# A change to a kernel

A Trainium2 kernel in raw Bass. Each change is traced through the code before it is run; then its result is given, and at the end why.

## The inputs

From the reference program:

~~~python
D_MODEL = 1024
BATCH = 1
SEQ = 1024
DEPTH = 1
HEAD_A = 64
N_HEADS_A = 8
C_A = N_HEADS_A * HEAD_A
R_DECAY = 64
R_ICLR = 64
R_VRES = 32
GN_EPS = HEAD_A * 1e-5
C_B = 512
CONV_W = 3
C_C = 512
POOL_WINDOWS = (2, 4, 8, 16)
N_POOL_GROUPS = 4
G_C = C_C // N_POOL_GROUPS
N_BRANCH = 3
BRANCH_W = 512
NORM_EPS = 1e-6
N_RWKV_IN = 4 * C_A + R_DECAY + R_ICLR
N_CONV_IN = 4 * C_B
N_POOL_IN = 2 * C_C
N_GATE_IN = N_BRANCH * D_MODEL
N_IN = N_RWKV_IN + N_CONV_IN + N_POOL_IN + N_GATE_IN
N_META = 16
CHUNK = 64
META_PAD = (-N_META) % CHUNK
N_FGROUPS = 4
FGROUP_DIM = 128
F_WIDTH = N_FGROUPS * FGROUP_DIM
N_HEADS = 8
HEAD_DK = 128
HEAD_DV = 128
QK_WIDTH = N_HEADS * HEAD_DK
V_WIDTH = N_HEADS * HEAD_DV
QKV_WIDTH = 2 * QK_WIDTH + V_WIDTH
CONV_K = 5
SPLIT_SIZES = (F_WIDTH, QKV_WIDTH, V_WIDTH, 4 * N_HEADS, D_MODEL, D_MODEL)
IN_WIDTH = sum(SPLIT_SIZES)
N_GROUPS = 8
EXPERTS_PER_GROUP = 8
N_EXPERTS = N_GROUPS * EXPERTS_PER_GROUP
TOP_K = 2
D_EXPERT = 256
def setup_inputs(seed=0):
    out = dict(first_inputs(seed))
    for name, value in second_inputs(seed + 1).items():
        if name != "x":
            out[name + "_2"] = value
    return out
def setup_inputs(seed=0):
    import zlib
    import numpy as np
    out = dict(_drawn_inputs(seed))
    spreads = {}
    factors = {'rwkv_w_up': 8.0,
     'rwkv_a0': 3.107,
     'rwkv_gn_b': 4.422,
     'a_log_bwd_2': 2.744,
     'out_norm_g_2': 3.628,
     'b_router_group_2': 17.89,
     'b_router_expert_2': 23.167}
    for name, (base, spread) in spreads.items():
        noise = np.random.default_rng([zlib.crc32(name.encode()), seed]).standard_normal(out[name].shape)
        drawn = base * np.exp(spread * noise) if base else spread * noise
        out[name] = jnp.asarray(drawn.astype(out[name].dtype))
    for name, factor in factors.items():
        out[name] = (out[name] * factor).astype(out[name].dtype)
    return out
~~~

## The kernel

This version passes the check below. Parts that the changes do not touch are left out, as marked.

~~~python
from contextlib import ExitStack, nullcontext
import numpy as np
import concourse.bass as bass
from concourse import mybir
F32 = mybir.dt.float32
I32 = mybir.dt.int32
F32R = mybir.dt.float32r
ALU = mybir.AluOpType
ACT = mybir.ActivationFunctionType
AX = mybir.AxisListType
ds = bass.ds
P = 128
# ... lines 13 to 19 left out
CT = C_BR // P
# ... lines 21 to 26 left out
GATE_AT = POOL_AT + N_POOL_IN
RC = 64
# ... lines 29 to 42 left out
HD = 2 * HEADS
# ... lines 44 to 49 left out
BT = 64
# ... lines 51 to 71 left out
class Plan:
    def __init__(self, sem, keys):
        self.sem, self.keys, self.n = sem, keys, len(keys)
        self.value = {k: i + 2 for i, k in enumerate(keys)}
# ... lines 76 to 89 left out
class Beside:
    def __init__(self, program):
        self.program = program
        self.place = next(program)
    def upto(self, place):
        while self.place is not None and self.place <= place:
            self.place = next(self.program, None)
# ... lines 97 to 112 left out
class Projection:
    def __init__(self, nc, ctx, name, kept, n_tok, w, dst):
# ... lines 115 to 128 left out
        self.next = 0
# ... lines 130 to 139 left out
class Stretch:
    def __init__(self, stream, turns, *ranges):
# ... lines 142 to 149 left out
        self.base = stream.next
        stream.next += turns * self.per
    def bank_in(self, st):
        bank = st.ps("tile_bank", [P, 2, len(self.pcs), 512])
# ... lines 154 to 163 left out
    def load(self, sp, i, u, width=P, column=None):
        s = self.place(u)
        sp.wait_ge(self.w_split, self.number(i, u) + 1)
        at = self.column_of(i, u, width) if column is None else slice(column, column + width)
        sp.dma_start(self.w_sb[:, s, :, 0:width], self.w[:, :, at]).then_inc(self.w_ld[s], 16)
# ... lines 169 to 176 left out
    def product(self, pe, i, u, width=P, between=None):
        s = self.place(u)
        pe.wait_ge(self.w_split, self.number(i, u) + 3)
        pe.wait_ge(self.evac, self.number(i, u) + 1)
        for n, (a, m) in enumerate(self.pcs):
            for k in range(KT):
                for z, (w_, h_) in enumerate(((self.w_hi, self.h_hi), (self.w_hi, self.h_lo), (self.w_lo, self.h_hi))):
                    last = pe.matmul(self.psum(s, n)[:width, 0:m], w_[:, s, k, 0:width], h_[:, k, a:a + m],
                                     start=(k == 0 and z == 0), stop=(k == KT - 1 and z == 2))
            if between and n < len(self.pcs) - 1:
                between(n)
        last.then_inc(self.mm_done, 1)
    def slices(self, pe, i, u):
# ... lines 190 to 192 left out
        for n, (a, m) in enumerate(self.pcs):
            for k in range(KT):
                for z, (w_, h_) in enumerate(((self.w_hi, self.h_hi), (self.w_hi, self.h_lo), (self.w_lo, self.h_hi))):
# ... lines 196 to 199 left out
                yield
    def share(self, j, turns):
        return range(self.per * j // turns, self.per * (j + 1) // turns)
    def store(self, act, i, u, width=P, func=ACT.Copy):
# ... lines 204 to 206 left out
        for n, (a, m) in enumerate(self.pcs):
# ... lines 208 to 211 left out
    def end_store(self, act):
        for s, q in enumerate(self.stored):
            act.wait_ge(q, 16 * ((self.base + self.turns * self.per + 1 - s) // 2) + 16)
def norm_project(nc, name, src, n_tok, rows, gain, stream, stretches, ident_d, rms_d):
    n_tiles = n_tok // rows
    h_hi, h_lo = stream.h_hi, stream.h_lo
    with ExitStack() as ctx:
# ... lines 219 to 222 left out
        XS, AHEAD = 4, 3
# ... lines 224 to 229 left out
        bank = st.ps("bank", [P, 8, 512])
# ... lines 231 to 241 left out
        for tiles, _, _ in stretches:
# ... lines 243 to 250 left out
        first, first_width, _ = stretches[0]
# ... lines 252 to 319 left out
        def _(pe):
# ... lines 321 to 330 left out
            each_tile(pe, lambda tiles, i, u, width, after: tiles.product(pe, i, u, width))
def conv_branch(nc, pT, conv_w, ybT, tiles):
    with ExitStack() as ctx:
# ... lines 334 to 361 left out
        def _(pe):
            for u in range(tiles.per):
                tiles.product(pe, 0, u)
# ... lines 365 to 406 left out
def pool_branch(nc, pT, pool_w, pool_scale, inv_cnt_d, ycT, tiles):
    with ExitStack() as ctx:
# ... lines 409 to 456 left out
        def _(dve):
# ... lines 458 to 467 left out
            for g, win in enumerate(POOL_WINDOWS):
# ... lines 469 to 472 left out
                while k < win:
# ... lines 474 to 485 left out
        def _(pe):
            for g in range(G):
                for n in range(tiles.per * g // (G - 1), tiles.per * (g + 1) // (G - 1) if g < G - 1 else tiles.per):
                    tiles.product(pe, 0, n)
# ... lines 490 to 496 left out
def rwkv_prepare(nc, pT, prm, blockones_d, chunk_mask_d, ar_d, bk_d, v_d, wc_d, bonus_d, sz_d, tiles):
    columns, mu_lora, w_up, a_up = prm
    with ExitStack() as ctx:
# ... lines 500 to 605 left out
        def _(pe):
            with pe.Fori(0, CT) as j:
                tiles.product(pe, j, 0)
# ... lines 609 to 618 left out
                for u in range(1, 3):
                    tiles.product(pe, j, u)
                for m in range(2):
# ... lines 622 to 625 left out
                    if m == 0:
                        tiles.product(pe, j, 3)
                for u in range(4, tiles.per):
                    tiles.product(pe, j, u)
# ... lines 630 to 687 left out
def rwkv_scan(nc, ar_d, bk_d, v_d, wc_d, masks_d, yT_d, tiles):
    NP = CT
    ROUNDS = 5
    SLOTS = 4
    HERE = NP // 2
    assert tiles.per == RCH and len(tiles.pcs) == 2
    with ExitStack() as ctx:
        st = Stage(nc, ctx, "scan")
        masks = st.sb("masks", [P, 4, RC])
        ar = st.sb("ar", [P, SLOTS, NP, 2, RC])
        bk = st.sb("bk", [P, SLOTS, NP, 2, RC])
        vb = st.sb("v", [P, SLOTS, NP, RC])
        wc = st.sb("wc", [P, NP, RCH])
        S = st.sb("S", [P, 2, NP, RC])
        gb = st.sb("gb", [P, 2, NP, 2, RC])
        gk = st.sb("gk", [P, 2, NP, 2, RC])
        nt0 = st.sb("nt0", [P, NP, RC])
        tok = st.sb("tok", [P, 2, NP, 2, RC])
        vt = st.sb("v_by_tokens", [P, 2, NP, RC])
        gv = st.sb("gv", [P, 2, NP, RC])
        pp = st.sb("p", [P, 2, NP, RC])
        nn = st.sb("powers", [P, 2, NP, 2, RC])
        nti = st.sb("nt_and_one", [P, 2, HERE, RC])
        rhs = st.sb("rhs", [P, NP, RC])
        U = st.sb("U", [P, NP, RC])
        yo = st.sb("y", [P, 2, NP, RC])
        bank = st.ps("bank", [P, 8, 512])
        TILE_B, A_B, B_B, R_B = 0, 2, 4, 6
        tiles.psum = lambda s, n: bank[:, TILE_B + n, :]
        cst = st.sem("consts_loaded")
        ld = st.sems("chunk_loaded", SLOTS)
        zero = st.sem("zeroed")
        stored = st.sems("y_stored")
        rounds = range(1, ROUNDS + 1)
        sides = range(2)
        pairs = (slice(0, HERE), slice(HERE, NP))
        order = [("gb",), ("nT",), ("tok",), ("gk",), ("NT", 1), ("v",), ("NT", 2), ("gv",), ("P", 1)]
        for r in rounds[2:]:
            order += [("NT", r), ("P", r - 1)]
        order += [("P", ROUNDS)]
        on_one_side = (("NT", 1), ("gv",), ("P", ROUNDS))
        pe = Plan(st.sem("pe_straight"), order)
        px = Plan(st.sem("pe_crossed"), [key for key in order if key not in on_one_side])
        dv_keys = []
        for key in order:
            if key[0] in ("gb", "nT", "gk"):
                dv_keys += [(*key, x) for x in sides] + ([("p0",)] if key[0] == "nT" else [])
            elif key[0] == "P" or (key[0] == "NT" and key[1] > 1):
                dv_keys.append(key)
        ac_keys = []
        for key in order:
            if key[0] in ("tok", "v"):
                ac_keys += [(*key, x) for x in sides]
            elif key not in (("gb",), ("nT",), ("gk",), ("P", ROUNDS)):
                ac_keys.append(key)
        dv = Plan(st.sem("dve_prepared"), dv_keys)
        ac = Plan(st.sem("act_prepared"), ac_keys)
        go = Plan(st.sem("pool_prepared"), [("NT", r) for r in rounds[:-1]])
        pr = Plan(st.sem("pe_recurred"), [("rhs",), ("U",), ("dS",), ("Y",)])
        qr = Plan(st.sem("pe_recurred_crossed"), [("rhs",), ("dS",), ("Y",)])
        dr = Plan(st.sem("dve_recurred"), [("rhs", 0), ("rhs", 1), ("sum", 0), ("sum", 1), ("S",), ("Y",)])
        ar_ = Plan(st.sem("act_recurred"), [("U",), ("Y",)])
        block = ctx.enter_context(nc.Block())
        N_LD = 3
        half = [slice(RC * x, RC * x + RC) for x in range(2)]
        heads = [(p, h) for p in range(NP) for h in half]
        away = lambda p, h: h if p < HERE else half[1 - half.index(h)]
        here = lambda p, h: h
        spot_of_powers = lambda r: away if r % 2 else here
        UP_STRICT, UP, LOW_STRICT, EYE = range(4)
        def region(b, at, n, w):
            return bank[:, b, at:at + n * w].rearrange("p (a t) -> p a t", t=w)
        @block.sync
        def _(sp):
            sp.dma_start(masks[:, :, :], masks_d).then_inc(cst, 16)
            sp.dma_start(wc[:, :, :], wc_d.rearrange("(p c) n -> c p n", c=P)).then_inc(cst, 16)
            ar_v = ar_d.rearrange("(p c) n w -> c n p w", c=P)
            bk_v = bk_d.rearrange("(p c) n w -> c n p w", c=P)
            v_v = v_d.rearrange("(p c) (n t) -> c n p t", c=P, t=RC)
            def load(c):
                q = c % SLOTS
                for dst, src in ((ar, ar_v), (bk, bk_v)):
                    sp.dma_start(dst[:, q, :, :, :].rearrange("c p w t -> c p (w t)"),
                                 src[:, c:c + 1, :, :].rearrange("c n p w -> c (n p) w")).then_inc(ld[q], 16)
                sp.dma_start(vb[:, q, :, :], v_v[:, c:c + 1, :, :].rearrange("c n p t -> c (n p) t")).then_inc(ld[q], 16)
            for c in range(SLOTS):
                load(c)
            for c in range(RCH):
                tiles.load(sp, 0, c + 1)
                if c + SLOTS < RCH:
                    pr.wait_turn(sp, c + 1)
                    qr.wait_turn(sp, c + 1)
                    load(c + SLOTS)
        @block.tensor
        def _(t):
            for plan in (pe, px, pr, qr):
                plan.begin(t)
            t.wait_ge(cst, 32)
# ... lines 786 to 801 stand in the diff
                x = key[0]
                a = lambda w: (lambda h, p: ar[h, q, p, w, :])
                b = lambda w: (lambda h, p: bk[h, q, p, w, :])
                both = lambda h, p: ar[h, q, p, :, :].rearrange("c w t -> c (w t)")
                eye = lambda h, p: masks[h, EYE, :]
                if x == "gb":
                    t.wait_ge(ld[q], 16 * N_LD * (c // SLOTS) + 16 * N_LD)
                    if c:
                        ac.wait(t, c - 1, "NT", ROUNDS)
                        dv.wait(t, c - 1, "NT", ROUNDS)
                    last, last_x = products(A_B, 0, 2 * RC, here, away, (b(0), both))
                elif x == "nT":
                    dv.wait_turn(t, c)
                    last, last_x = products(B_B, 0, RC, here, away, (a(0), b(0)))
                elif x == "tok":
                    dv.wait(t, c, "gb", 1)
                    for m in range(2):
                        last, last_x = products(A_B, m * NP * RC // 2, RC, here, away, (b(m), eye))
                elif x == "gk":
                    dv.wait(t, c, "nT", 1)
                    last, last_x = products(B_B, 0, 2 * RC, here, away, (b(1), both))
                elif x == "v":
                    dv.wait(t, c, "gk", 1)
                    last, last_x = products(B_B, 0, RC, here, away, (lambda h, p: vb[h, q, p, :], eye))
                elif x == "gv":
                    ac.wait(t, c, "v", 1)
                    _, last = products(B_B, 0, RC, away, away, (lambda h, p: gk[h, s, p, 0, :], lambda h, p: vt[h, s, p, :]))
                elif x == "NT":
                    r = key[1]
                    o = (r + 1) % 2
                    if r == 1:
                        dv.wait(t, c, "p0")
                        ac.wait(t, c, "tok", 1)
                        n, nt = (lambda h, p: gb[h, s, p, 0, :]), (lambda h, p: nt0[h, p, :])
                        i, to = away, away
                    else:
                        ac.wait(t, c, "NT", r - 1)
                        if r > 2:
# ... lines 840 to 853 stand in the diff
                        dv.wait(t, c, "p0")
                        ac.wait(t, c, "gv")
                    else:
                        dv.wait(t, c, "P", r - 1)
                        ac.wait(t, c, "P", r - 1)
                    ac.wait(t, c, "NT", r)
                    if r < ROUNDS:
                        go.wait(t, c, "NT", r)
                    else:
                        dv.wait(t, c, "NT", r)
                    nt = lambda h, p: nn[h, r % 2, p, 1, :] if p < HERE or r == ROUNDS else nti[h, r % 2, p - HERE, :]
                    i = spot_of_powers(r)
                    to = spot_of_powers(r + 1) if r < ROUNDS else i
                    last, last_x = products(B_B, 0, RC, i, to, (nt, lambda h, p: pp[h, s, p, :]))
                    if r == ROUNDS:
                        last = last_x
                pe.step(last, *key)
                if key not in on_one_side:
                    px.step(last_x, *key)
            def recur(c, x):
                s, q = c % 2, c % SLOTS
                S_ = lambda h, p: S[h, s, p, :]
                U_ = lambda h, p: U[h, p, :]
                a = lambda w: (lambda h, p: ar[h, q, p, w, :])
                tk = lambda m: (lambda h, p: tok[h, s, p, m, :])
                v_ = lambda h, p: vt[h, s, p, :]
                inner = ((U_, lambda h, p: gb[h, s, p, 1, :]), (v_, lambda h, p: gk[h, s, p, 1, :]))
                if x == "rhs":
                    dr.wait_turn(t, c)
                    ar_.wait_turn(t, c)
                    last, last_x = products(R_B, 0, RC, here, away, (a(0), S_))
                elif x == "U":
                    dv.wait(t, c, "P", ROUNDS)
                    dr.wait(t, c, "rhs", 1)
                    _, last = products(R_B, 0, RC, away, away, (lambda h, p: pp[h, s, p, :], lambda h, p: rhs[h, p, :]))
                elif x == "dS":
                    ar_.wait(t, c, "U")
                    last, last_x = products(R_B, 0, RC, away, here, (tk(0), U_), (tk(1), v_))
# ... lines 892 to 902 stand in the diff
            for key in order[:-1]:
                prepare(0, key)
            recur(0, "rhs")
            prepare(0, order[-1])
            for c in range(RCH):
                slices = tiles.slices(t, 0, c)
                more = iter(order if c + 1 < RCH else ())
                def upto(*key):
                    for k in more:
                        prepare(c + 1, k)
                        if k == key:
                            return
                def fill(n):
                    for _ in range(n):
                        next(slices, None)
                upto("gb")
                fill(1)
                recur(c, "U")
                upto("nT")
                fill(1)
                recur(c, "dS")
                upto("tok")
                fill(1)
                upto("gk")
                recur(c, "Y")
                fill(1)
                upto("NT", 1)
                fill(1)
                upto("v")
                for r in rounds[1:]:
                    upto("NT", r)
                    fill(1)
                    upto("P", r - 1)
                    fill(2 if r > 2 else 1)
                fill(2)
                if c + 1 < RCH:
                    recur(c + 1, "rhs")
                upto("P", ROUNDS)
                fill(16)
        @block.vector
        def _(v):
            dv.begin(v)
            dr.begin(v)
            v.memset(S[:, 0, :, :], 0.0).then_inc(zero, 1)
            v.wait_ge(cst, 32)
            spread = lambda m, n: masks[:, m, :].unsqueeze(1).broadcast_to([P, n, RC])
            ups = masks[:, UP_STRICT:UP + 1, :].rearrange("c w t -> c (w t)").unsqueeze(1).broadcast_to([P, HERE, P])
            def prepare(c, key):
                s = c % 2
                x, *w = key
                if x in ("gb", "gk"):
                    z, = w
                    b, g = (A_B, gb) if x == "gb" else (B_B, gk)
                    if key == ("gb", 0) and c >= 2:
                        pr.wait_turn(v, c - 1)
                        qr.wait_turn(v, c - 1)
                    (px if z else pe).wait(v, c, x)
                    dv.step(v.tensor_tensor(g[:, s, pairs[z], :, :].rearrange("c p w t -> c p (w t)"), region(b + z, 0, HERE, 2 * RC), ups, ALU.mult), *key)
                elif x == "nT":
                    z, = w
                    (px if z else pe).wait(v, c, x)
                    dv.step(v.tensor_tensor(nt0[:, pairs[z], :], region(B_B + z, 0, HERE, RC), spread(LOW_STRICT, HERE), ALU.mult), *key)
                elif x == "p0":
                    dv.wait(v, c, "gb", 1)
                    dv.step(v.tensor_tensor(pp[:, s, :, :], gb[:, s, :, 0, :], spread(EYE, NP), ALU.add), x)
                elif x == "NT":
                    r, = w
                    px.wait(v, c, *key)
                    if r > 2:
                        go.wait(v, c, "NT", r - 2)
                    if r < ROUNDS:
                        to, of = nn[:, r % 2, pairs[1], :, :].rearrange("p a x t -> p (a x t)"), bank[:, A_B + 1, 0:2 * HERE * RC]
                    else:
                        to, of = nn[:, r % 2, pairs[1], 1, :], region(A_B + 1, 0, HERE, RC)
                    dv.step(v.tensor_copy(to, of), *key)
                else:
                    r, = w
                    some = pairs[0] if r < ROUNDS else slice(0, NP)
                    pe.wait(v, c, *key)
                    dv.step(v.tensor_tensor(pp[:, s, some, :], pp[:, s, some, :], region(B_B, 0, some.stop, RC), ALU.add), *key)
            def recur(c, x):
                s = c % 2
                if x == "rhs":
                    ac.wait(v, c, "gv")
                    for z, done in enumerate((pr, qr)):
                        done.wait(v, c, "rhs")
                        dr.step(v.tensor_tensor(rhs[:, pairs[z], :], region(R_B + z, 0, HERE, RC), gv[:, s, pairs[z], :], ALU.add), "rhs", z)
                elif x == "dS":
                    for z, done in enumerate((pr, qr)):
                        done.wait(v, c, "dS")
                        dr.step(v.tensor_tensor(S[:, 1 - s, pairs[z], :], S[:, s, pairs[z], :], region(R_B + z, 0, HERE, RC), ALU.add), "sum", z)
                    dr.wait(v, c, "sum", 1)
                    dr.step(v.tensor_tensor(S[:, 1 - s, :, :], S[:, 1 - s, :, :], wc[:, :, c:c + 1].broadcast_to([P, NP, RC]), ALU.mult), "S")
                else:
                    ar_.wait(v, c, "Y")
                    qr.wait(v, c, "Y")
                    dr.step(v.tensor_tensor(yo[:, s, pairs[1], :], yo[:, s, pairs[1], :], region(R_B + 1, 0, HERE, RC), ALU.add), "Y")
# ... lines 1000 to 1022 left out
        def _(a):
# ... lines 1024 to 1027 left out
            def prepare(c, key):
                s = c % 2
                x, *w = key
                if x == "tok":
# ... lines 1032 to 1036 left out
                    ac.step(a.activation(tok[:, s, pairs[z], :, :].rearrange("p a m t -> p m a t"),
                                         bank[:, A_B + z, 0:2 * HERE * RC].rearrange("p (m a t) -> p m a t", m=2, t=RC), ACT.Copy), *key)
                elif x == "v":
                    z, = w
                    (px if z else pe).wait(a, c, x)
                    ac.step(a.activation(vt[:, s, pairs[z], :], region(B_B + z, 0, HERE, RC), ACT.Copy), *key)
                elif x == "gv":
                    pe.wait(a, c, x)
                    ac.step(a.activation(gv[:, s, :, :], region(B_B, 0, NP, RC), ACT.Copy), x)
                elif x == "NT":
                    r, = w
                    pe.wait(a, c, *key)
                    if r == 1:
                        go.wait_turn(a, c)
                        to, of = nn[:, 1, :, :, :].rearrange("p a x t -> p (a x t)"), bank[:, A_B, 0:2 * NP * RC]
                    elif r < ROUNDS:
                        to, of = nn[:, r % 2, pairs[0], :, :].rearrange("p a x t -> p (a x t)"), bank[:, A_B, 0:2 * HERE * RC]
                    else:
                        to, of = nn[:, r % 2, pairs[0], 1, :], region(A_B, 0, HERE, RC)
                    ac.step(a.activation(to, of, ACT.Copy), *key)
                else:
                    px.wait(a, c, *key)
                    ac.step(a.activation(pp[:, s, pairs[1], :], region(B_B + 1, 0, HERE, RC), ACT.Copy), *key)
# ... lines 1060 to 1065 left out
            for c in range(RCH):
# ... lines 1067 to 1073 left out
                ar_.step(a.activation(U[:, :, :], region(R_B, 0, NP, RC), ACT.Copy), "U")
# ... lines 1075 to 1078 left out
                ar_.step(a.activation(yo[:, c % 2, :, :], region(R_B, 0, NP, RC), ACT.Copy), "Y")
# ... lines 1080 to 1086 left out
        def _(g):
            go.begin(g)
            g.wait_ge(cst, 32)
            for c in range(RCH):
                for r in rounds[:-1]:
# ... lines 1092 to 1099 left out
                    go.step(g.tensor_tensor(nti[:, r % 2, :, :], nn[:, r % 2, pairs[1], 1, :],
                                            masks[:, EYE, :].unsqueeze(1).broadcast_to([P, HERE, RC]), ALU.add), "NT", r)
def rwkv_finish(nc, yT_d, bonus_d, sz_d, gn_w, gn_b, blockmean_d, gn_eps_d, yaT, tiles):
    with ExitStack() as ctx:
# ... lines 1104 to 1145 left out
        def _(pe):
# ... lines 1147 to 1161 left out
            tiles.product(pe, 0, 0)
# ... lines 1163 to 1166 left out
            tiles.product(pe, 0, 1)
# ... lines 1168 to 1231 left out
def gate_merge_out(nc, name, n_tok, rows, branches, gates, w_out, post_gain, resid_in, resid_out, neghalf_d, copy=None, router=None):
# ... lines 1233 to 1237 left out
    with ExitStack() as ctx:
# ... lines 1239 to 1266 left out
        gain = st.sb("gain", [P, D]) if post_gain is not None else None
        if router:
            assert post_gain is None and max(kts) == KT and n_tok >= D
# ... lines 1270 to 1298 left out
        bank = st.ps("bank", [P, 8, 512])
# ... lines 1300 to 1350 left out
        def units(eng, step, first=True, opened=None, behind_first=None, spare=None):
            last = KT // 2 - 1
            for n in range(NB):
# ... lines 1354 to 1367 left out
                ks = list(beside_branch[n])
# ... lines 1369 to 1376 left out
        def _(sp):
# ... lines 1378 to 1384 left out
            def load_consts():
                if copy:
                    sp.dma_start(*copy).then_inc(copied, 16)
                if post_gain is not None:
# ... lines 1389 to 1413 left out
        def _(pe):
            pe.sem_inc(prod, 2)
            def multiply(unit, behind):
# ... lines 1417 to 1420 left out
                for c, (a, w) in enumerate(pcs):
                    for k in range(kts[n]):
                        for z, (w_, y_) in enumerate(((wb_hi, y_hi), (wb_hi, y_lo), (wb_lo, y_hi))):
# ... lines 1424 to 1428 left out
            def out_product(i, s):
                pe.wait_ge(staged, 2 * i + s + 3)
                pe.wait_ge(o_rdy, 2 * i + s + 1)
                for c in range(2):
                    for k in range(KT):
                        if c == 0:
                            wait_w_out(pe, k + 1)
                        for z, (m_, w_) in enumerate(((stg_hi, wo_hi), (stg_hi, wo_lo), (stg_lo, wo_hi))):
# ... lines 1437 to 1480 left out
        def _(act):
# ... lines 1482 to 1533 left out
            if not router:
                with act.Fori(0, turns) as i:
                    for s in range(2):
                        if post_gain is not None:
# ... lines 1538 to 1558 left out
        def _(pool):
# ... lines 1560 to 1571 left out
            if post_gain is not None:
# ... lines 1573 to 1585 left out
        def _(dve):
# ... lines 1587 to 1590 left out
            def split_unit(n, i, s):
                at = number(n, i, s)
                k = kts[n]
                dve.wait_ge(wb_ld[s], pair_loads(n, i))
                dve.wait_ge(prod, at + 1)
                dve.tensor_copy(wb_hi[:, s, 0:k, :], wb[:, s, 0:k, :]).then_inc(wb_hi_rdy, 1)
                dve.wait_ge(wb_hi_rdy, at + 1)
                dve.tensor_tensor(wb_lo[:, s, 0:k, :], wb[:, s, 0:k, :], wb_hi[:, s, 0:k, :].bitcast(F32), ALU.subtract).then_inc(wb_split, 1)
            def gate_unit(unit, behind):
                n, i, s = unit
                at = number(*unit)
                if behind:
                    split_unit(*behind)
                dve.wait_ge(prod, at + 3)
                dve.wait_ge(sig, at + 1)
                total = lambda a, w: mT[:, ds(2 * i + s, 1), a:a + w].rearrange("p a t -> p (a t)")
                for q, (a, w) in enumerate(pcs):
                    ins = dve.tensor_tensor(tmp[:, a:a + w] if n else total(a, w), gate[:, s, a:a + w], bank[:, 4 * s + q, 0:w], ALU.mult)
                ins.then_inc(used, 1)
                if n:
                    dve.wait_ge(used, at + 3)
# ... lines 1612 to 1638 left out
            def stage(i, s):
                at = mT[:, :, ds(i * (2 * rows) + s * rows, rows)]
                dve.tensor_copy(stg_hi[:, s, :, :], at).then_inc(stg_hi_rdy, 1)
                dve.wait_ge(stg_hi_rdy, 2 * i + s + 1)
                dve.tensor_tensor(stg_lo[:, s, :, :], at, stg_hi[:, s, :, :].bitcast(F32), ALU.subtract).then_inc(staged, 1)
# ... lines 1644 to 1647 left out
            if post_gain is not None:
                dve.wait_ge(gain_ld, 16)
            def finish(i, s):
# ... lines 1651 to 1653 left out
                if post_gain is None:
# ... lines 1655 to 1709 left out
def heads_qkv(nc, p2T, taps_d, ones_d, eps_d, qT_d, kT_d, vT_d, tiles):
    with ExitStack() as ctx:
# ... lines 1712 to 1730 left out
        bank = st.ps("bank", [P, 2, 512])
# ... lines 1732 to 1795 left out
        def _(t):
            pp.begin(t)
            t.wait_ge(ones_rdy, 1)
            with t.Fori(0, HEADS // PER) as g:
                for u in range(PER):
# ... lines 1801 to 1812 left out
                    for n in range(TPH - 1):
                        tiles.product(t, g, TPH * u + n)
                    head_sums((0, 1))
                    tiles.product(t, g, TPH * u + TPH - 1, between=lambda c: head_sums((2 * c + 2, 2 * c + 3)))
# ... lines 1817 to 1830 left out
        def _(a_):
# ... lines 1832 to 1834 left out
            def roots(h):
                for j, (q, c) in enumerate(sums):
# ... lines 1837 to 1870 left out
def fourier_and_decays(nc, p2T, chan_d, fold_d, yfT, alog_d, dtb_d, dirs_d, chunk_mask_d, ident_d, gc_d, tot_d, etot_d, sc_d):
    with ExitStack() as ctx:
# ... lines 1873 to 1902 left out
        bank = st.ps("bank", [P, 8, 512])
# ... lines 1904 to 1960 left out
        def _(t):
# ... lines 1962 to 1985 left out
            for g in range(G):
# ... lines 1987 to 1989 left out
                if g == 1:
                    t.wait_ge(ld, 16 * 9)
                    for n, (src, q) in enumerate(((gc, (dv, 9)), (b, (ac, 1)))):
                        t.wait_ge(*q)
                        for c in range(NCH):
                            at = n * (NCH * HD) + c * HD
                            last = t.transpose(bank[:ROWS, D_B, at:at + HD], src[:, c * ROWS:(c + 1) * ROWS], ident[:HD, :HD])
# ... lines 1997 to 2107 left out
def delta_scan(nc, p2T, qT_d, kT_d, vT_d, gc_d, etot_d, sc_d, dmask_d, strict_d, ident_d, eye_d, gout_d, ydT):
    R, N, H = ROWS, LEN, HEADS
    CA = 64
    ROUNDS = 5
# ... lines 2112 to 2114 left out
    with ExitStack() as ctx:
# ... lines 2116 to 2140 left out
        S = st.sb("S", [P, 2, 2, P])
# ... lines 2142 to 2150 left out
        bank = st.ps("bank", [P, 8, 512])
        U_B, DS_B, O_B, NT_B, P_B, A_B = 0, 1, 2, (3, 4), (5, 6), 7
# ... lines 2153 to 2177 left out
        a_place = {("v", 0): 2, ("v", 1): 3, ("v", 2): 4, ("k", 0): 5, ("k", 1): 6, ("k", 2): 7,
                   ("diff", 0): 2, ("clamp", 0): 3, ("diff", 1): 4, ("clamp", 1): 5,
                   **{key: 11 + i for i, key in enumerate(FILLS)}, **{("T", u): 18 + u for u in range(TU)}}
        d_place = {"square": 1, "ms": 2, "rstd": 2, ("y", 0): 8, ("y", 1): 9, ("y", 2): 10}
        pe_order = [("n", f) for f in range(NF)]
        for i, w in enumerate(powers):
# ... lines 2184 to 2222 left out
        def slot(w, g):
            return bank[:, A_B, 0:GROUPS[g][1] * w].rearrange("p (c w) -> p c w", w=w)
        def cs(g):
            return slice(GROUPS[g][0], GROUPS[g][0] + GROUPS[g][1])
        def chunks(g):
            return enumerate(range(GROUPS[g][0], GROUPS[g][0] + GROUPS[g][1]))
# ... lines 2229 to 2307 left out
        def _(t):
# ... lines 2309 to 2312 left out
            def prepare(h):
                s = h % 3
                for x, src in (("v", vT[:, :]), ("k", kT[:, s, :])):
                    for g in range(NG):
                        yield a_place[x, g]
# ... lines 2318 to 2325 left out
                        for j, c in chunks(g):
                            last = t.transpose(bank[:R, A_B, j * P:(j + 1) * P], src[:, tk(c)], ident[:, :])
                        pa.step(last, x, g)
                for i, (x, g) in enumerate(FILLS):
                    yield a_place[x, g]
# ... lines 2331 to 2337 left out
                    for j, c in chunks(g):
                        last = t.matmul(bank[:R, A_B, j * R:(j + 1) * R], src[:, tk(c)], kT[:, s, tk(c)], start=True, stop=True)
                    pa.step(last, x, g)
                for u in range(TU):
                    yield a_place["T", u]
# ... lines 2343 to 2346 left out
                    for j, (d, c) in enumerate(t_mats(u)):
                        last = t.transpose(bank[:R, A_B, j * R:(j + 1) * R], dd[:, d, c, :], ident[:R, :R])
                    pa.step(last, "T", u)
            def invert(h):
                s = h % 2
                nt = lambda r, d, c, p: nt0[p, s, d, c, p] if r == 0 else nn[p, r % 2, d * NCH + c, 1, :]
                n = lambda r, d, c, p: nn[p, r % 2, d * NCH + c, 0, :]
                other = lambda p: part[1 - part.index(p)]
                def straight(b, at, lhsT, rhs):
                    for p in part:
                        last = t.matmul(bank[p, b, at * CA:(at + 1) * CA], lhsT(p), rhs(p), start=True, stop=True)
                    return last
                def crossed(b, at, lhsT, rhs):
                    for p in part:
                        last = t.matmul(bank[other(p), b, at * CA:(at + 1) * CA], lhsT(p), rhs(p), start=True, stop=True)
                    return last
                eye_of = lambda p: ident[p, p]
                for f in range(NF):
                    yield b_place["n", f]
# ... lines 2366 to 2371 left out
                    for j in range(len(fill[f])):
                        d, c = fill[f][j]
                        last = straight(fill_bank[f], j, lambda p: nt(0, d, c, p), eye_of)
                        if f < 2 and j < len(cross[f]):
                            last_x = crossed((NT_B[1], P_B[1])[f], j, lambda p: nt(0, 1, cross[f][j], p), eye_of)
                    pb.step(last, "n", f)
                    if f < 2:
                        px.step(last_x, "n", f)
                def product(i):
                    r, u = powers[i]
                    yield b_place["P", r, u]
                    ab.wait(t, h, "NT", r, u)
                    gx.wait(t, h, "nti", r, u)
                    if i:
                        vb.wait(t, h, "P", *powers[i - 1])
                        vx.wait(t, h, "P", *powers[i - 1])
                    if r == 1:
                        gb.wait(t, h, "pc", 2 if u == NU - 1 else 0)
                    for j, c in enumerate(unit(u)):
                        last = straight(P_B[0], j, lambda p: nt(r, 0, c, p), lambda p: pc[p, c, :])
                        last_x = crossed(P_B[1], j, lambda p: nti[p, c, :], lambda p: pc[p, NCH + c, :])
                    pb.step(last, "P", r, u)
                    px.step(last_x, "P", r, u)
                for i, (r, u) in enumerate(powers):
                    yield b_place["NT", r, u]
# ... lines 2397 to 2402 left out
                    for j, c in enumerate(unit(u)):
                        if r < ROUNDS:
                            straight(NT_B[0], 2 * j, lambda p: nt(r - 1, 0, c, p), lambda p: n(r - 1, 0, c, p))
                            crossed(NT_B[1], 2 * j, lambda p: nt(r - 1, 1, c, p), lambda p: n(r - 1, 1, c, p))
                        at = 2 * j + 1 if r < ROUNDS else j
                        last = straight(NT_B[0], at, lambda p: n(r - 1, 0, c, p), lambda p: nt(r - 1, 0, c, p))
                        last_x = crossed(NT_B[1], at, lambda p: n(r - 1, 1, c, p), lambda p: nt(r - 1, 1, c, p))
                    pb.step(last, "NT", r, u)
                    px.step(last_x, "NT", r, u)
                    if i:
                        yield from product(i - 1)
                yield from product(len(powers) - 1)
                for g in halves:
                    yield b_place["pt", g]
                    vb.wait(t, h, "P", *powers[-1])
                    vx.wait(t, h, "P", *powers[-1])
                    for j, c in enumerate(hc(g)):
# ... lines 2420 to 2423 left out
                for g in halves:
                    yield b_place["ym", g]
                    for j, c in enumerate(hc(g)):
                        for d in dirs:
                            to, of = part[d], part[1 - d]
                            last = t.matmul(bank[to, P_B[g], j * CA:(j + 1) * CA], nt0[of, s, d, c, to], pc[of, d * NCH + c, :], start=True, stop=True)
                    px.step(last, "ym", g)
                for g in halves:
                    yield b_place["w", g]
                    ab.wait(t, h, "pt", g)
                    vb.wait(t, h, "ym", g)
                    for j, c in enumerate(hc(g)):
# ... lines 2436 to 2477 left out
            def finish(h):
                for g in range(NG):
                    yield d_place["y", g]
# ... lines 2481 to 2489 left out
                    for j, c in chunks(g):
                        last = t.transpose(bank[:, A_B, j * R:(j + 1) * R], o[:, h % 2, c, :], ident[:R, :R])
# ... lines 2492 to 2494 left out
        def _(v):
# ... lines 2496 to 2501 left out
            def prepare(h):
                s = h % 2
                for d in dirs:
                    yield a_place["diff", d]
# ... lines 2506 to 2511 left out
                    yield a_place["clamp", d]
# ... lines 2513 to 2515 left out
                for x, g in FILLS:
                    yield a_place[x, g]
                    for d in dirs:
                        to = nt0[:R, s, d, cs(g), 0:R] if x == "kk" else dd[:, d, cs(g), :]
                        ga.wait(v, h, "strict", d)
                        pa.wait(v, h, x, g)
                        va.step(v.tensor_tensor(to, to, slot(R, g)[:R], ALU.mult), x, g, d)
            def invert(h):
                s, s4 = h % 2, h % 4
                wide = lambda k: eye[:, :].unsqueeze(1).broadcast_to([P, k, CA])
                for z in range(2):
                    yield b_place["n", z]
# ... lines 2528 to 2533 left out
                for r, u in powers:
                    yield b_place["P", r, u]
# ... lines 2536 to 2542 left out
                for g in halves:
                    yield b_place["ym", g]
                    px.wait(v, h, "ym", g)
                    vb.step(v.tensor_copy(ym[:, hs(g), :], blocks(P_B[g], NCH // 2)), "ym", g)
                for g in halves:
                    yield b_place["w", g]
                    if h >= 2:
                        pr.wait_turn(v, h - 1)
                    for d in dirs:
                        to, of = rows[d], rows[1 - d]
                        w = of.stop - of.start
                        pb.wait(v, h, "w", g)
                        vb.step(v.tensor_tensor(pp[to, s, d, hs(g), of], blocks(NT_B[g], NCH // 2)[to, :, 0:w],
                                                sc[to, s4, d, BETA, hs(g)].unsqueeze(2).broadcast_to([to.stop - to.start, NCH // 2, w]), ALU.mult),
# ... lines 2557 to 2606 left out
            def finish(h):
                yield d_place["ms"]
# ... lines 2609 to 2611 left out
                for g in range(NG):
                    yield d_place["y", g]
# ... lines 2614 to 2616 left out
                    vd.step(v.scalar_tensor_tensor(zT[:, a:a + w], bank[:, A_B, 0:w], gout[:, 0:1], zT[:, a:a + w], ALU.mult, ALU.mult), "y", g)
            windows(prepare, invert, recur, finish)
        @block.scalar
        def _(a_):
            for plan in (aa, ab, ax, ar, ad):
                plan.begin(a_)
            def prepare(h):
# ... lines 2624 to 2633 left out
                yield a_place["v", 0]
                by_tokens("v", 0)
                yield a_place["v", 1]
                by_tokens("v", 1)
                yield a_place["clamp", 0]
                exp(0)
                yield a_place["v", 2]
                by_tokens("v", 2)
                yield a_place["k", 0]
                by_tokens("k", 0)
                yield a_place["clamp", 1]
                exp(1)
                yield a_place["k", 1]
                by_tokens("k", 1)
                yield a_place["k", 2]
                by_tokens("k", 2)
                for u in range(TU):
                    yield a_place["T", u]
                    pa.wait(a_, h, "T", u)
                    aa.step(a_.activation(qkT[:, s, :, :, :].rearrange("r d c t -> r (d c) t")[:, 4 * u:4 * u + 4, :],
                                          bank[:R, A_B, 0:4 * R].rearrange("p (c w) -> p c w", w=R), ACT.Copy), "T", u)
            def invert(h):
                for f in range(NF):
                    yield b_place["n", f]
                    pb.wait(a_, h, "n", f)
                    if f < 2:
                        to = nn[:, 0, f * NCH:f * NCH + 8, 0, :]
                        src = blocks(fill_bank[f], 8)
                    else:
                        to = nn[:, 0, :, 0, :].rearrange("p (d c) w -> p c d w", d=2)[:, 8:NCH, :, :]
                        src = bank[:, fill_bank[f], 0:4 * CA].rearrange("p (c d w) -> p c d w", d=2, w=CA)
                    ab.step(a_.activation(to, src, ACT.Copy), "n", f)
                for r, u in powers:
                    yield b_place["NT", r, u]
# ... lines 2668 to 2675 left out
                for g in halves:
                    yield b_place["pt", g]
# ... lines 2678 to 2710 left out
            def finish(h):
                yield d_place["square"]
# ... lines 2713 to 2716 left out
        def _(g_):
# ... lines 2718 to 2722 left out
            def prepare(h):
                s = h % 2
                for d in dirs:
                    yield a_place["clamp", d]
# ... lines 2727 to 2734 left out
            def invert(h):
                s, s4 = h % 2, h % 4
                for f in (0, 2):
                    yield b_place["n", f]
# ... lines 2739 to 2745 left out
                for r, u in powers:
                    yield b_place["NT", r, u]
# ... lines 2748 to 2750 left out
                for d in dirs:
                    yield b_place["P", ROUNDS, NU - 1]
# ... lines 2753 to 2760 left out
            def finish(h):
                yield d_place["rstd"]
# ... lines 2763 to 2768 left out
def expert_blocks(nc, lg, cst_d, hn_d, wg_d, wu_d, wd_d, weight_d, y_d, resid2, gain_d, out):
    with ExitStack() as ctx:
        st = Stage(nc, ctx, "ex")
        R, NT = ROWS, NCH
        half = NT // 2
# ... lines 2774 to 2777 left out
        WS = TURN
        XS = PT
# ... lines 2780 to 2785 left out
        before = st.sb("before", [P, P])
# ... lines 2787 to 2815 left out
        bank = st.ps("bank", [P, 8, 512])
# ... lines 2817 to 2880 left out
        at = {"shifted": 6, "picked": 21, "gap": 22}
        def in_use(eng, i, q):
            return eng.If(i * PT + q < pairs[eng])
        def done(i, b, before=0):
            return i * TURN + (b + 1 + before)
        def pair(i, q, before=0):
# ... lines 2887 to 2896 left out
        def _(sp):
            for dst, src in loads_:
                sp.dma_start(dst, src).then_inc(cst, 16)
            def load_gate_up(e, ws):
                for n, w_d in enumerate((wg_d, wu_d)):
# ... lines 2902 to 2912 left out
            def load_weights(i, q):
                e = [sp.value_load(table[0:1, ds(i * TURN + b, 1)], min_val=0, max_val=N_EXP - 1) for b in (2 * q, 2 * q + 1)]
                for u, b in enumerate((2 * q, 2 * q + 1)):
                    sp.wait_ge(gu_done, done(i, b))
                    load_gate_up(e[u], b % WS)
                for u, b in enumerate((2 * q, 2 * q + 1)):
# ... lines 2919 to 2985 left out
        def _(t):
# ... lines 2987 to 2991 left out
            t.wait_ge(dv, at["picked"])
            for n, m in enumerate((before, ones)):
                for u in range(2):
                    last = t.matmul(bank[:R, PRE_B + 2 * n + u, 0:half * N_EXP], m[:R, :R],
                                    ew[:, 1, u * half:(u + 1) * half, :].rearrange("r t e -> r (t e)"), start=True, stop=True)
# ... lines 2997 to 3014 left out
            def gate_up(i, b):
                s, at, ws = (b // 2) % XS, (b % 2) * BT, b % WS
# ... lines 3017 to 3020 left out
                for k in range(KT):
                    for m in range(M):
                        last = t.matmul(bank[m * BT:(m + 1) * BT, GU_B + b % 2, 0:2 * P], xT[:, s, k, at:at + BT],
# ... lines 3024 to 3052 left out
        def _(a):
            a.sem_inc(y_rdy, 2)
            c = Steps(a, ac)
            a.wait_ge(dv, at["shifted"])
            c.then(a.activation(gw[:, 0, :, :], gw[:, 0, :, :], ACT.Exp))
            a.wait_ge(dv, at["gap"])
# ... lines 3059 to 3077 left out
        def _(v):
# ... lines 3079 to 3098 left out
            assert c.n == at["shifted"]
# ... lines 3100 to 3104 left out
            for j, m in enumerate((M1, M2)):
# ... lines 3106 to 3114 left out
            assert (c.n - 1, c.n) == (at["picked"], at["gap"]), c.n
            c.then(v.memset(base[:, 0, :], 0.0))
            v.wait_ge(pre_done, 1)
            for t in range(NT):
                c.then(v.tensor_tensor(base[:, t + 1, :], base[:, t, :],
                                       bank[:R, PRE_B + 2 + t // half, (t % half) * N_EXP:(t % half + 1) * N_EXP], ALU.add))
# ... lines 3121 to 3126 left out
            for u in range(2):
                th = slice(u * half, (u + 1) * half)
                last = v.tensor_tensor(elm[:, th, :], base[:, th, :],
                                       bank[:R, PRE_B + u, 0:half * N_EXP].rearrange("r (t e) -> r t e", e=N_EXP), ALU.add)
# ... lines 3131 to 3227 left out
def constants():
    t = np.arange(P)
    one = np.ones((P, P))
# ... lines 3231 to 3239 left out
    c = {
# ... lines 3241 to 3250 left out
        "ones": one,
# ... lines 3252 to 3266 left out
def laid_out(a):
    mu = a["mu_shift"][0]
    per_channel = [a[k][0].reshape(-1) for k in ("rwkv_w0", "rwkv_a0", "rwkv_k_k", "rwkv_k_a", "rwkv_r_k")]
    return {
# ... lines 3271 to 3274 left out
        "rwkv_columns": np.ascontiguousarray(np.stack(per_channel + list(mu[:4 * C_BR].reshape(4, C_BR)), axis=1)),
# ... lines 3276 to 3281 left out
def build(nc, t, c, out):
# ... lines 3283 to 3297 left out
    with ExitStack() as kept_ctx:
# ... lines 3299 to 3306 left out
        at = GATE_AT
        def some(n):
            nonlocal at
            at += n * P
            return stream.stretch(1, (at - n * P, n))
        conv_branch(nc, pT, t["conv_taps_cols"], ybT, some(3))
        pool_branch(nc, pT, t["pool_w"][0], t["pool_scale_cols"], c["inv_cnt"], ycT, some(3))
        rwkv_scan(nc, ar_d, bk_d, v_d, wc_d, c["chunk_masks"], yT_d, some(RCH))
        rwkv_finish(nc, yT_d, bonus_d, sz_d, t["gn_w_cols"], t["gn_b_cols"], c["blockmean"], c["gn_eps"], yaT, some(2))
        assert at == N_IN
    gates = [pT[GATE_AT + n * D:GATE_AT + (n + 1) * D, :] for n in range(3)]
    wb = t["w_branch"][0]
    gate_merge_out(nc, "mix1", SEQ, P, [(wb[n], y) for n, y in enumerate((yaT, ybT, ycT))], gates,
# ... lines 3320 to 3367 left out
~~~

## The check

Each version is built for the chip and then run in the instruction-level simulator with its race detector on. The run must end, and the outputs must be finite and agree with the reference within bounds. A version can fail by a data race, a semaphore race, a deadlock, NaN or inf, wrong values, a read of memory that it has not written, or a refusal by the build. The simulator fills memory that was never written with NaN and refuses most reads of bytes that still belong to an earlier tile.

## Change 1, to the kernel above

~~~diff
--- before.py
+++ after.py
@@ -786,16 +786,25 @@
             t.wait_ge(zero, 1)
             def product(b, at, pitch, p, i, o, *operands, w=None):
                 x, a = (0, p) if i(p, half[0]) == o(p, half[0]) and p >= HERE else (p // HERE, p % HERE)
-                for h in half:
-                    out = bank[o(p, h), b + x, at + a * pitch:at + a * pitch + (w or pitch)]
-                    for n, (lhsT, rhs_) in enumerate(operands):
+                for n, (lhsT, rhs_) in enumerate(operands):
+                    for h in half:
+                        out = bank[o(p, h), b + x, at + a * pitch:at + a * pitch + (w or pitch)]
                         last = t.matmul(out, lhsT(i(p, h), p), rhs_(i(p, h), p), start=(n == 0), stop=(n == len(operands) - 1))
-                return last
+                    yield last
+            def together(*some):
+                lasts = [None] * len(some)
+                going = list(enumerate(some))
+                while going:
+                    for k, one in list(going):
+                        last = next(one, None)
+                        if last is None:
+                            going.remove((k, one))
+                        else:
+                            lasts[k] = last
+                return lasts
             def products(b, at, w, i, o, *operands):
-                for p in range(NP):
-                    last = product(b, at, w, p, i, o, *operands)
-                    if p == HERE - 1:
-                        straight = last
+                for p in range(HERE):
+                    straight, last = together(*[product(b, at, w, m, i, o, *operands) for m in (p, p + HERE)])
                 return straight, last
             def prepare(c, key):
                 s, q = c % 2, c % SLOTS
@@ -840,14 +849,15 @@
                             dv.wait(t, c, "NT", r - 1)
                         n, nt = (lambda h, p: nn[h, o, p, 0, :]), (lambda h, p: nn[h, o, p, 1, :])
                         i, to = spot_of_powers(r - 1), spot_of_powers(r)
-                    for p in range(NP):
+                    for p in range(HERE):
+                        two = (p, p + HERE)
                         if r < ROUNDS:
-                            product(A_B, 0, 2 * RC, p, i, to, (nt, n), w=RC)
-                            last_x = product(A_B, RC, 2 * RC, p, i, to, (n, nt), w=RC)
+                            together(*[product(A_B, 0, 2 * RC, m, i, to, (nt, n), w=RC) for m in two])
+                            last, last_x = together(*[product(A_B, RC, 2 * RC, m, i, to, (n, nt), w=RC) for m in two])
                         else:
-                            last_x = product(A_B, 0, RC, p, i, to, (n, nt))
-                        if p == HERE - 1 or r == 1:
-                            last = last_x
+                            last, last_x = together(*[product(A_B, 0, RC, m, i, to, (n, nt)) for m in two])
+                    if r == 1:
+                        last = last_x
                 else:
                     r = key[1]
                     if r == 1:
@@ -892,11 +902,8 @@
                 else:
                     dr.wait(t, c, "sum", 1)
                     for p in range(HERE):
-                        product(R_B, 0, RC, p, here, here, (S_, a(1)), *inner)
-                    for p in range(HERE, NP):
-                        last = product(R_B, 0, RC, p, here, here, (S_, a(1)))
-                    for p in range(HERE, NP):
-                        last_x = product(R_B, 0, RC, p, away, here, *inner)
+                        _, last_x = together(product(R_B, 0, RC, p, here, here, (S_, a(1)), *inner), product(R_B, 0, RC, p + HERE, away, here, *inner))
+                    last, _ = together(*[product(R_B, 0, RC, p, here, here, (S_, a(1))) for p in (NP - 1, HERE)])
                 pr.step(last, x)
                 if x != "U":
                     qr.step(last_x, x)
~~~

### Trace

1. Hunks in order.
 - `product` becomes a generator: operands are the outer loop, halves the inner, with a yield after each operand.
 - `together` is new. It advances several generators in turn and returns the last matmul of each.
 - `products` runs pairs p and p+HERE side by side. It touches every bank pair A_B, B_B, R_B and the instructions that carry `pe`, `px`, `pr` and `qr`.
 - `prepare` "NT" does the same over A_B and A_B+1, with `last` and `last_x` taken from `together`.
 - `recur` "Y" is regrouped over R_B and R_B+1. Its `last` feeds `pr` and its `last_x` feeds `qr`.

2. Numbers. C_A is 512, so CT = NP = 4 and HERE = 2. RC = 64, and the halves are partitions 0-63 and 64-127. A product goes to (x, a) = (0, p) when input and output halves agree and p >= 2, and otherwise to (p//2, p%2). So p = 2, 3 go to bank b+1 when crossed and to bank b at columns 128 and 192 when straight.

3. Does the new operand/half order break accumulation? For p=0 in "Y" the issue is n=0 on half 0, n=0 on half 1, n=1 on half 0, and so on. Half 0 writes quadrants 0-1 and half 1 writes quadrants 2-3. The Trainium skill's PSUM page says a first matmul clears bits over the bank times the quadrants written. The start on half 1 therefore leaves half 0's bits alone. Closed by `out = bank[o(p, h), b + x, ...]`.

4. Do two open groups share a bank and quadrant under `together`? The only groups with several operands are in "Y": `product(R_B, 0, RC, p, here, here, (S_, a(1)), *inner)` and `product(R_B, 0, RC, p + HERE, away, here, *inner)`. For p=0 the first has x=0. The second has p=2 with away != here, so x = 2//2 = 1, bank R_B+1. The groups are in separate banks. On p=1 the new start in R_B comes after p=0's three operands are all issued, and matmuls run in order. Elsewhere each product has one operand with start and stop both true, so clearing bits loses nothing. Closed.

5. Do different row tiles meet in one bank and quadrant? Straight products in bank b have input half equal to output half. Crossed ones (away to here, or here to away) are all in b+1, where each output half has one input half. "NT" 1, "gv" and "U" are away-away: input and output halves are equal, in bank b. Closed by the x rule.

6. `together` mechanics with three and two operands. Trips 1 and 2 advance both. On trip 3 the first gives the last matmul of its third operand and the second gives None and is removed. On trip 4 the first is removed. The loop walks `list(going)`, a copy, so removal is safe. The return is [last matmul of the first, last matmul of the second]. With one operand each, the first generator's matmuls are issued before the second's.

7. `products`, final trip p=1: product 1 is issued, then product 3. `straight` is product 1's last matmul and `last` is product 3's.
 - Crossed uses (gb, nT, tok, gk, v, rhs, dS, P 1-4): after `straight` only product 3 follows, in b+1, and `px` or `qr` carries it. Bank b is complete at `straight`.
 - Uses with all four pairs in bank b: "gv" and "U" take `_, last`, and P 5 has `last = last_x`. All are product 3, issued last.
 - "tok" runs m=0 and then m=1, keeping m=1's pair.
 Closed.

8. "NT". For r=1, away-away, everything is in A_B, and `if r == 1: last = last_x` takes product 3 of the second group, the last issued. For r = 2 to 4 the spots alternate, so `last` is product 1 in A_B and `last_x` is product 3 in A_B+1, each the final write to its bank. For r=5, spot 4 is here and spot 5 is away, so it is crossed too. Closed.

9. "Y", first part. The p=1 trip leaves `last_x` as crossed product 3's final matmul, the last writer of R_B+1. `qr.step(last_x, x)` is sound for that bank.

10. "Y", last line: `last, _ = together(*[product(R_B, 0, RC, p, here, here, (S_, a(1))) for p in (NP - 1, HERE)])`. The list is (3, 2). By step 6 the issue is product 3 on halves 0 and 1, then product 2 on halves 0 and 1. `last` is the first entry, product 3's second matmul. Product 2's two matmuls come after it and are dropped into `_`. Then `pr.step(last, x)` puts the increment on product 3. Is anything covering product 2? `qr` sits on a still earlier matmul. So neither "Y" increment covers the write to R_B columns 128 to 191, or the reads of `ar[:, q, 2, 1, :]` and `S[:, s, 2, :]`. In the old order p=2 came before p=3, and the increment covered both.

11. Who relies on it? ScalarE reads `region(R_B, 0, NP, RC)` into `yo`, which includes columns 128 to 191. Its wait is in left-out lines 1075 to 1078, but the recurrence's only "Y" increments from TensorE are `pr` and `qr`, and both precede product 2. The skill's TensorE page says matmuls complete in program order. That makes product 3's increment cover earlier matmuls, not the later ones. Product 2's writes are thus unordered with ScalarE's read of the same bank and quadrants.

12. A reader whose waits are printed: sync does `pr.wait_turn(sp, c + 1)` and `qr.wait_turn(sp, c + 1)`, then `load(c + SLOTS)`. For c=0 that load refills slot 4 % 4 = 0 of `ar`. Product 2 of chunk 0 reads `ar[h, 0, 2, 1, :]` as its moving operand. The turn ends with the "Y" increments, and both are on matmuls issued before product 2. The DMA write and the TensorE read have no edge between them either.

13. Could the early increment only starve a waiter? Each plan still gets one step per key in the same sequence, so the counts hold and no deadlock follows. In timing, product 2 may well land before ScalarE's read, so values might come out right. The missing ordering stays whatever the timing.

14. Weighing. Accumulation bits, banks, counts and operand legality close. The fault is in "Y" from chunk 0: product 2 is issued behind the matmul that signals completion. ScalarE's read of R_B against that matmul write meets it first, and the refill of `ar` slot 0 is a second instance. The missing edge exists on every schedule, while wrong values would only follow on some. The forecast is that the race detector reports a data race in PSUM bank R_B.

Verdict before the run: it fails with a data race (chance of passing: 4 in 100).

### Result

The version failed with a data race.

~~~text
PsumBankConflict: PSUM bank conflict (core 0): Activation READ(scan_bank_ps) and the earlier PE WRITE(scan_bank_ps) both use PSUM bank 6, partitions 0-31, and nothing orders them: the earlier instruction is PE instruction #2632 and engine Activation is only synchronized with PE instructions through #2631.
Prior Instruction I-2468 :  PE Matmult out=[dt.float32@scan_bank_ps_set+3200:[[4096, 64], [1, 64]]] in=[dt.float32@scan_ar_sb_set+320:[[2048, 64], [1, 64]], dt.float32@scan_S_sb_set+128:[[512, 64], [1, 64]]] start_tensor_calc=True stop_tensor_calc=True tile_size=(64, 64) tile_position=(0, 0) 
Current Instruction I-8157 : ACT Activation wait:S[scan_pe_recurred]>=5 out=[dt.float32@scan_y_sb_set:[[512, 128], [1, 256]]] in=[dt.float32@scan_bank_ps_set+3072:[[4096, 128], [1, 256]], 0, 1, 0] func=ActivationFunctionType.Copy  update:S[scan_act_recurred]++1
~~~

## Trying a fix

Steps 10 and 11 found it. PE #2632 writes scan_bank offset 3200 = 6*512 + 128, product 2 in bank 6, reading ar +320 and S +128. Activation waits only for scan_pe_recurred >= 5, the "Y" value, which reaches PE #2631. The increment must ride on the matmul issued last, so the second entry of the returned list is kept.

~~~diff
--- before.py
+++ after.py
@@ -904,5 +904,5 @@
                     for p in range(HERE):
                         _, last_x = together(product(R_B, 0, RC, p, here, here, (S_, a(1)), *inner), product(R_B, 0, RC, p + HERE, away, here, *inner))
-                    last, _ = together(*[product(R_B, 0, RC, p, here, here, (S_, a(1))) for p in (NP - 1, HERE)])
+                    _, last = together(*[product(R_B, 0, RC, p, here, here, (S_, a(1))) for p in (HERE, NP - 1)])
                 pr.step(last, x)
                 if x != "U":
~~~

Products 2 and 3 are now issued in that order, and `last` is product 3's matmul on half 1, the final one of "Y". Its `pr` increment covers all of R_B and the reads of `ar` and `S`, so the refill closes too. `qr` stays on the last write to R_B+1. Counts per key do not change. The other uses of `together` keep the last matmul of each bank. The remaining risk is a left-out wait that leaned on the old straight-before-crossed order. Chance of passing: 93 in 100.

The patched version passed the check.

The run confirms that with products 2 and 3 in that order and the second result kept, no race, hang or wrong value is reported; the patched version was not run on a chip. The patch cures the fault and gives up none of the pairing. "so the refill closes too" rests on the left-out `wait_turn`, so it is likely rather than shown. No run tested another hunk alone.

## Why change 1 failed

Matmuls complete in program order, as step 11 says, so an increment covers what was issued up to its matmul and nothing behind it. Before the change, `for p in range(HERE, NP)` left `last` on the straight product issued last. A chip can be harmed too: the Trainium skill's PSUM page says a TensorE write meeting a ScalarE read in one bank and quadrant raises `PSUM_COLLISION` and can give wrong data.

The trace in hindsight. The forecast was right. Step 10 decided it, and step 11 named the colliding read. Step 4 is false in "The only groups with several operands are in "Y"" and in "Elsewhere each product has one operand": "dS" passes `(tk(0), U_), (tk(1), v_)`. It is still safe, since its paired products are in R_B and R_B+1. Step 2's "columns 128 and 192 when straight" holds for pitch 64 only; "NT" 1 has pitch 128, giving 256 and 384. Step 11 rested on a left-out wait, which the message settles. Step 12's missing edge rests on the left-out `wait_turn` and on what `w_split` orders; it is likely, but the message does not show it.

To carry over. When matmuls are regrouped or reordered, expand the new issue order and check that a matmul whose increment the waiter waits for is, or is issued after, the last matmul, of those not held behind the waiter, that writes a PSUM bank and quadrant the waiter reads or overwrites, or whose operands it overwrites. The highest index does not show that.
